# A change to a kernel

A Trainium2 kernel in Tile. Each change is traced through the code before it is run; then its result is given, and at the end why.

## The inputs

From the reference program:

~~~python
D_MODEL = 1024
BATCH = 1
SEQ = 512
DEPTH = 2
D_NSA = 512
D_LRU = 512
D_CONV = 512
D_MIX = D_NSA + D_LRU + D_CONV
HEAD_DIM = 64
N_HEADS = D_NSA // HEAD_DIM
N_KV = 2
N_REP = N_HEADS // N_KV
KV_W = N_KV * HEAD_DIM
L_CMP = 32
S_CMP = 16
CMP_HIDDEN = 256
L_SLC = 64
K_SEL = 16
WINDOW = 512
Q_BLOCK = 128
N_BRANCH = 3
ROPE_THETA = 10000.0
LRU_BLOCKS = 8
LRU_BLOCK_W = D_LRU // LRU_BLOCKS
LRU_CONV = 4
LRU_C = 8.0
CONV_K = 31
EPS = 1e-6
NEG = -1e30
FORCE = 1e4
COL_SIZES = (D_NSA, KV_W, KV_W, KV_W, KV_W, KV_W, KV_W, N_HEADS * N_BRANCH,
             D_NSA, D_LRU, D_LRU, D_CONV, D_CONV, D_CONV)
N_IN = D_NSA * 2 + KV_W * 6 + N_HEADS * N_BRANCH + D_LRU * 2 + D_CONV * 3
kernel_name = "hybrid_nsa_rglru_conformer_parallel"
_drawn_inputs = setup_inputs
def setup_inputs(seed: int = 0) -> dict:
    key = jax.random.key(seed)
    ks = jax.random.split(key, 24)
    f32 = jnp.float32
    nrm = lambda k, shape, s: jax.random.normal(k, shape, f32) * s
    u = jax.random.uniform(ks[13], (DEPTH, D_LRU), f32, 0.9, 0.999)
    sg = u ** (1.0 / LRU_C)
    lam = jnp.log(sg / (1.0 - sg))
    return {
        "x": jax.random.normal(ks[0], (BATCH, SEQ, D_MODEL), f32),
        "positions": jnp.broadcast_to(jnp.arange(SEQ, dtype=jnp.int32), (BATCH, SEQ)),
        "norm_g": 1.0 + nrm(ks[1], (DEPTH, D_MODEL), 0.02),
        "w_in": nrm(ks[2], (DEPTH, D_MODEL, N_IN), D_MODEL ** -0.5),
        "b_gate": nrm(ks[3], (DEPTH, N_HEADS * N_BRANCH), 0.02),
        "cmp_pos": nrm(ks[4], (DEPTH, 2, L_CMP, HEAD_DIM), 0.02),
        "cmp_w1": nrm(ks[5], (DEPTH, 2, L_CMP * HEAD_DIM, CMP_HIDDEN), (L_CMP * HEAD_DIM) ** -0.5),
        "cmp_w2": nrm(ks[6], (DEPTH, 2, CMP_HIDDEN, HEAD_DIM), CMP_HIDDEN ** -0.5),
        "lru_conv_w": nrm(ks[7], (DEPTH, LRU_CONV, D_LRU), LRU_CONV ** -0.5),
        "lru_conv_b": nrm(ks[8], (DEPTH, D_LRU), 0.02),
        "lru_w_a": nrm(ks[9], (DEPTH, LRU_BLOCKS, LRU_BLOCK_W, LRU_BLOCK_W), LRU_BLOCK_W ** -0.5),
        "lru_b_a": nrm(ks[10], (DEPTH, D_LRU), 0.02),
        "lru_w_i": nrm(ks[11], (DEPTH, LRU_BLOCKS, LRU_BLOCK_W, LRU_BLOCK_W), LRU_BLOCK_W ** -0.5),
        "lru_b_i": nrm(ks[12], (DEPTH, D_LRU), 0.02),
        "lru_lam": lam,
        "conv_dw_w": nrm(ks[14], (DEPTH, CONV_K, D_CONV), CONV_K ** -0.5),
        "conv_dw_b": nrm(ks[15], (DEPTH, D_CONV), 0.02),
        "conv_ln_g": 1.0 + nrm(ks[16], (DEPTH, D_CONV), 0.02),
        "conv_ln_b": nrm(ks[17], (DEPTH, D_CONV), 0.02),
        "conv_w_pw2": nrm(ks[18], (DEPTH, D_CONV, D_CONV), D_CONV ** -0.5),
        "w_out": nrm(ks[19], (DEPTH, D_MIX, D_MODEL), D_MIX ** -0.5),
        "final_g": 1.0 + nrm(ks[20], (D_MODEL,), 0.02),
    }
def setup_inputs(seed=0):
    import zlib
    import numpy as np
    out = dict(_drawn_inputs(seed))
    spreads = {}
    factors = {'norm_g': 4.4,
     'b_gate': 8.0,
     'cmp_pos': 8.0,
     'lru_b_a': 22.215,
     'lru_b_i': 8.0,
     'conv_dw_b': 4.775,
     'conv_ln_g': 8.0,
     'conv_ln_b': 8.0,
     'final_g': 8.762}
    for name, (base, spread) in spreads.items():
        noise = np.random.default_rng([zlib.crc32(name.encode()), seed]).standard_normal(out[name].shape)
        drawn = base * np.exp(spread * noise) if base else spread * noise
        out[name] = __import__('jax').numpy.asarray(drawn.astype(out[name].dtype))
    for name, factor in factors.items():
        out[name] = (out[name] * factor).astype(out[name].dtype)
    return out
~~~

## The kernel

This version passes the check below. Parts that the changes do not touch are left out, as marked.

~~~python
from contextlib import ExitStack
from types import SimpleNamespace
import concourse.bass as bass
import concourse.tile as tile
from concourse import mybir
from concourse._compat import with_exitstack
F32 = mybir.dt.float32
F32R = mybir.dt.float32r
BF16 = mybir.dt.bfloat16
I32 = mybir.dt.int32
AF = mybir.ActivationFunctionType
OP = mybir.AluOpType
AX = mybir.AxisListType
T = 512
DM = 1024
DEPTH = 2
NIN = 4376
EPS = 1e-6
BIG = 1e30
COL = dict(q=0, k_c=512, v_c=640, k_s=768, v_s=896, k_w=1024, v_w=1152, z_nsa=1304, u_lru=1816, z_lru=2328,
           glu_a=2840, glu_b=3352, z_conv=3864)
TWO_PI = 6.283185307179586
def split_two_pi():
    import numpy as np
    parts, rest = [], TWO_PI
    for _ in range(3):
        m = np.float32(rest)
        bits = np.array([m], np.float32).view(np.uint32) & np.uint32(0xFFFFF000)
        p = float(bits.view(np.float32)[0])
        parts.append(p)
        rest -= p
    return parts
LAST_ROWS = "s10 c s00 r30 s01 r20 d r10 t00 o0 t01 s11 v00 v01 r21 L N2 t10 W t11 r31 N3 o1 v10 v11 T2 r11 N1 r01 " \
            "T3 r00 N0 V2 T1 V3 T0 V1 V0"
START = "q3 c3 e3 p30 p31 q2 c2 w0 e2 t30 p20 t31 q1 p21 c1 w1 e1 t20 p10 t21 q0 p11 c0 w2 e0 t10 p00 t11 p01 t00 t01"
@with_exitstack
def tile_hybrid_trunk(ctx, tc, x_in, positions, norm_g, w_in, b_gate, cmp_pos, cmp_w1, cmp_w2, lru_conv_w,
                      lru_conv_b, lru_w_a, lru_b_a, lru_w_i, lru_b_i, lru_lam, conv_dw_w, conv_dw_b, conv_ln_g,
                      conv_ln_b, conv_w_pw2, w_out, final_g, inv_freq, out):
    nc = tc.nc
    ctx.enter_context(nc.allow_non_contiguous_dma(reason="small parameter vectors"))
    V, S, G, PE, SP = nc.vector, nc.scalar, nc.gpsimd, nc.tensor, nc.sync
    const = ctx.enter_context(tc.tile_pool(name="const", bufs=1))
    main = ctx.enter_context(tc.tile_pool(name="main", bufs=1))
    wpool = ctx.enter_context(tc.tile_pool(name="wpool", bufs=2))
    work = ctx.enter_context(tc.tile_pool(name="work", bufs=2))
    psum = ctx.enter_context(tc.tile_pool(name="psum", bufs=2, space=bass.MemoryType.PSUM))
    TAGS = dict(h=4, p=10, P=4, t=16)
    def big(name, dt=F32, tag="t"):
        return main.tile([128, 512], dt, name=name, tag=tag, bufs=TAGS[tag])
    def pair(name, dt=F32):
        return main.tile([128, 2, 512], dt, name=name, tag="p", bufs=TAGS["p"])
    def quad(name):
        return main.tile([128, 4, 512], F32R, name=name, tag="h", bufs=TAGS["h"])
    ident = const.tile([128, 128], F32, name="ident")
    identb = const.tile([128, 128], BF16, name="identb")
    zeros, one = (lambda z: (z[:, :192], z[0:1, 384:]))(big("zeros"))
    ones = const.tile([128, 1], F32, name="ones")
    mask = const.tile([128, 512], BF16, name="mask")
    maskb = mask[:, 384:]
    cmask = const.tile([128, 4, 32], BF16, name="cmask")
    seen = const.tile([128, 1], F32, name="seen")
# ... lines 63 to 65 left out
    power = const.tile([128, 1], F32, name="power")
# ... lines 67 to 76 left out
    fold = const.tile([124, 2, 32], F32, name="fold")
# ... lines 78 to 82 left out
    vcz = const.tile([128, 2, 2, 64], F32R, name="vcz")
    G.memset(vcz.bitcast(F32), 0.0)
    saved = [tc.dram_tile([128, 2, 512], F32, name=f"xs{t}") for t in range(4)]
    def load_x(l, X, order):
        for t in order:
            X[t] = pair(f"x{t}")
            SP.dma_start(out=X[t], in_=saved[t] if l else x_in[0, t * 128:(t + 1) * 128, :].rearrange(
                "p (a c) -> p a c", a=2))
        return X
    ctab = const.tile([128, 512], F32, name="ctab")
    stab = const.tile([128, 512], F32, name="stab")
    def rope_tables():
        c1, c2, c3 = split_two_pi()
        inv = const.tile([128, 2], F32, name="inv")
        SP.dma_start(out=inv, in_=inv_freq)
        pi = big("pi", I32)
        SP.dma_start(out=pi, in_=bass.AP(tensor=positions.tensor, offset=positions.offset, ap=[[0, 128], [1, 512]]))
        ang = big("ang")
        V.tensor_copy(ang, pi)
        V.tensor_scalar(ang, ang, inv[:, 0:1], None, op0=OP.mult)
        ki = big("ki", I32)
        V.tensor_scalar(ki, ang, 1.0 / TWO_PI, None, op0=OP.mult)
        kf = big("kf")
        V.tensor_copy(kf, ki)
        khi = big("khi", I32)
        V.tensor_scalar(khi, ki, 12, 12, op0=OP.arith_shift_right, op1=OP.arith_shift_left)
        kh = big("kh")
        V.tensor_copy(kh, khi)
        kl = big("kl")
        V.tensor_tensor(kl, kf, kh, op=OP.subtract)
        for c in (c1, c2, c3):
            for k in (kh, kl):
                V.scalar_tensor_tensor(ang, k, -c, ang, op0=OP.mult, op1=OP.add)
        V.tensor_scalar(ang, ang, 3.1415925, -3.1415925, op0=OP.min, op1=OP.max)
        S.activation(stab, ang, AF.Sin)
        V.tensor_scalar(stab, stab, inv[:, 1:2], None, op0=OP.mult)
        S.activation(ctab, ang, AF.Sin, scale=0.5)
        V.tensor_tensor(ctab, ctab, ctab, op=OP.mult)
        V.tensor_scalar(ctab, ctab, -2.0, 1.0, op0=OP.mult, op1=OP.add)
    def cast(out, in_):
        S.copy(out, in_)
    def lower(out, in_, hi, eng=None):
        (eng or V).tensor_tensor(out, in_, hi.bitcast(F32), op=OP.subtract)
    def raw_tile():
        return wpool.tile([128, 2048], F32, name="raw", tag="raw", bufs=2)
    def w_cols(l, *cols, rows=(0, 8)):
        k0, nk = rows
        n = sum(c[1] for c in cols)
        r = raw_tile()[:, :nk * n].rearrange("p (k c) -> p k c", k=nk)
        o = 0
        for c, m in cols:
            SP.dma_start(out=r[:, :, o:o + m],
                         in_=w_in[l, k0 * 128:(k0 + nk) * 128, c:c + m].rearrange("(k p) c -> p k c", p=128))
            o += m
        return r
    def w_tiles(l, name):
        for a in range(2):
            r = w_cols(l, (COL[name] + a * 256, 256))
            for i in range(2):
                yield w_pair(r, i * 128)
    def w_split(src, into=None):
        if into:
            hi, lo = into
        else:
            hi = wpool.tile([128, 1024], F32R, name="whi", tag="whi", bufs=3)
            lo = wpool.tile([128, 1024], F32R, name="wlo", tag="wlo", bufs=3)
            hi, lo = (w.rearrange("p (k c) -> p k c", k=src.shape[1]) for w in (hi, lo))
        cast(hi, src)
        lower(lo, src, hi)
        return hi, lo
    def w_pair(r, c0):
        parts = w_split(r[:, :, c0:c0 + 128])
        return [[part[:, k, :] for k in range(8)] for part in parts]
    turn = [0]
    def acc(wide=False):
        turn[0] += 1
        if wide and turn[0] % 2:
            return psum.tile([128, 512], F32, name="acc", tag="ps", bufs=3)
        return psum.tile([128, 512], F32, name="acc", tag="acc", bufs=2)
    def proj(Hh, Hl, w):
        p = acc(True)
        hi, lo = w
        n = 0
        for k in range(8):
            for w, h in ((hi, Hh), (hi, Hl), (lo, Hh)):
                PE.matmul(p, w[k], h[k], start=n == 0, stop=n == 23)
                n += 1
        return p
    def root_seed(y, v4):
        s = work.tile([128, 2], F32, name="nw", tag="nw", bufs=4)
        G.tensor_tensor(y, v4, power, op=OP.pow)
        V.tensor_scalar(s[:, 0:1], v4, -1.0, None, op0=OP.mult)
        return s
    def root_step(y, s):
        V.scalar_tensor_tensor(s[:, 1:2], y, s[:, 0:1], y, op0=OP.mult, op1=OP.mult)
        V.scalar_tensor_tensor(y, s[:, 1:2], 3.0, y, op0=OP.add, op1=OP.mult)
    def rsqrt(y, v4):
        root_step(y, root_seed(y, v4))
    def rms_norm(x, gb, name, last=False):
        y = pair(name)
        ss = work.tile([128, 4], F32, name="ss", tag="ss", bufs=4)
# ... lines 184 to 196 left out
    def load_g(ap):
        g = pair("g")
        SP.dma_start(out=g, in_=bass.AP(tensor=ap.tensor, offset=ap.offset, ap=[[0, 128], [512, 2], [1, 512]]))
        return g
    def opening(l, X):
# ... lines 202 to 204 left out
        WV, wv, hs, ss, sd = [None] * 8, [], {}, {}, {}
        def load_wv(*rows):
            wv.append(w_cols(l, (COL["v_s"], 128), (COL["v_w"], 152), rows=rows))
        def load_bg():
            o.bg = work.tile([128, 24], F32, name="bg", tag="bg", bufs=1)
            SP.dma_start(out=o.bg, in_=bass.AP(tensor=b_gate.tensor, offset=b_gate[l].offset, ap=[[0, 128], [1, 24]]))
        def loads():
            load_wv(0, 6)
            load_wv(6, 2)
            o.gb = load_g(norm_g[l])
            load_bg()
        def turned(t, n):
            p = psum.tile([128, 4, 128], F32, name="pt", tag="tr", bufs=2)
            for k in range(4):
                PE.transpose(p[:, k, :], hs[t][:, n, k * 128:(k + 1) * 128], ident)
            sl = slice(t * 128, (t + 1) * 128)
            o.last = [S.copy(H2[0][n][:, :, sl], p),
                      V.tensor_tensor(H2[1][n][:, :, sl], p, H2[0][n][:, :, sl].bitcast(F32), op=OP.subtract)]
        def value_weights(j):
            n = 3 if j < 2 else 2
            src = wv[j][:, :n] if len(wv) == 3 else wv[j // 2][:, 3 * j % 6:3 * j % 6 + n, :]
            hi, lo = (main.tile([128, 4 if j == 2 else 2, 512], F32R, name="wv",
                                tag=(f"kh{j}", f"kl{j}")[w] if j < 2 else f"qs{w}", bufs=1) for w in range(2))
            hi, lo = (w.rearrange("p a b -> p (a b)")[:, :n * 280].rearrange("p (k c) -> p k c", k=n) for w in (hi, lo))
            cast(hi, src)
            lower(lo, src, hi)
            WV[3 * j:3 * j + n] = [(hi[:, k], lo[:, k]) for k in range(n)]
        def norm(t):
            SP.dma_start(out=saved[t], in_=X[t])
            hs[t] = rms_norm(X[t], o.gb, "hnat", t == 0)
        def values(t):
            p = acc()
            sl = slice(t * 128, (t + 1) * 128)
            m = 0
            for k in range(8):
                for w, h in ((WV[k][0], o.Hh), (WV[k][0], o.Hl), (WV[k][1], o.Hh)):
                    PE.matmul(p[:, 0:280], h[k][:, sl], w, start=m == 0, stop=m == 23)
                    m += 1
            v = main.tile([128, 4, 2, 64], F32R, name="vv", tag="vv", bufs=4)
            pv = p[:, 0:256].rearrange("p (b d) -> p b d", b=4)
            S.copy(v[:, :, 0, :], pv)
            V.tensor_tensor(v[:, :, 1, :], pv, v[:, :, 0, :].bitcast(F32), op=OP.subtract)
            o.VV[t] = v
            gt = main.tile([128, 24], F32, name="gt", tag="gt", bufs=4)
            V.tensor_tensor(gt, p[:, 256:280], o.bg, op=OP.add)
            S.activation(gt, gt, AF.Tanh, scale=0.5)
            V.tensor_scalar(gt, gt, 0.5, 0.5, op0=OP.mult, op1=OP.add)
            o.GT[t] = gt
        def turned_tile(t):
            for n in range(2):
                turned(t, n)
        def weights():
            for j in range(3):
                value_weights(j)
# ... lines 259 to 270 left out
        gp = [psum.tile([128, 512], F32, name="acc", tag="ps", bufs=3) for n in range(2)]
        for n in range(2):
            PE.matmul(gp[n], one, grow[:, n * 512:(n + 1) * 512], start=True, stop=True)
        def squares(t):
            hs[t] = pair("hnat")
            ss[t] = work.tile([128, 4], F32, name="ss", tag="ss", bufs=4)
            S.activation(hs[t], X[t], AF.Square, accum_out=ss[t][:, 0:1])
        def seed(t):
            V.tensor_scalar(ss[t][:, 3:4], ss[t][:, 0:1], 4.0 / DM, 4.0 * EPS, op0=OP.mult, op1=OP.add)
            sd[t] = root_seed(ss[t][:, 2:3], ss[t][:, 3:4])
        def product(t, n):
            V.scalar_tensor_tensor(hs[t][:, n], X[t][:, n], ss[t][:, 2:3], gp[n], op0=OP.mult, op1=OP.mult)
        steps = dict(q=squares, c=seed, e=lambda t: root_step(ss[t][:, 2:3], sd[t]), p=product, t=turned, w=value_weights)
        with tc.manual_schedule(engines={mybir.EngineType.Activation, mybir.EngineType.DVE}):
            for step in START.split():
                steps[step[0]](*map(int, step[1:]))
        for t in (3, 2, 1, 0):
            values(t)
        return o
    def layer(l, X, o):
        Hh, Hl, VV, GT = o.Hh, o.Hl, o.VV, o.GT
        def chan(name, src2d, n):
            t = main.tile([128, 4, n], F32, name=name, tag=name, bufs=1)
            nat = big("nat")
            SP.dma_start(out=nat[:n], in_=src2d)
            p = psum.tile([128, 4, 32], F32, name="pt", tag="tr", bufs=2)
            for ct in range(4):
                PE.transpose(p[:, ct, :n], nat[:n, ct * 128:(ct + 1) * 128], ident[:n, :n])
            V.tensor_copy(t, p[:, :, :n])
            return t
        dww = chan("dww", conv_dw_w[l], 31)
        V.tensor_scalar(dww, dww, 0.5, None, op0=OP.mult)
        prm = main.tile([128, 4, 16], F32, name="prm", tag="prm", bufs=1)
        nat = big("nat")
        for i, a in enumerate((conv_dw_b, conv_ln_g, conv_ln_b, lru_conv_b, lru_b_a, lru_b_i, lru_lam)):
            SP.dma_start(out=nat[i:i + 1], in_=a[l:l + 1, :])
        SP.dma_start(out=nat[7:11], in_=lru_conv_w[l])
        pp = psum.tile([128, 4, 32], F32, name="pt", tag="tr", bufs=2)
        for ct in range(4):
            PE.transpose(pp[:, ct, :11], nat[:11, ct * 128:(ct + 1) * 128], ident[:11, :11])
        V.tensor_copy(prm[:, :, :11], pp[:, :, :11])
        DWB, LNG, LNB, LCB, LBA, LBI, LAM, LCW, CA, CN, HBA, HBI = 0, 1, 2, 3, 4, 5, 6, 7, 11, 12, 13, 14
        sp = work.tile([128, 4, 6], F32, name="sp", tag="sp", bufs=1)
        lam = prm[:, :, LAM]
        V.tensor_scalar(sp[:, :, 0], lam, -1.0, None, op0=OP.mult)
        V.tensor_tensor(sp[:, :, 1], lam, sp[:, :, 0], op=OP.min)
        S.activation(sp[:, :, 1], sp[:, :, 1], AF.Exp)
        V.tensor_scalar(sp[:, :, 2], sp[:, :, 1], 2.0, None, op0=OP.add)
        V.reciprocal(sp[:, :, 2], sp[:, :, 2])
        V.tensor_tensor(sp[:, :, 1], sp[:, :, 1], sp[:, :, 2], op=OP.mult)
        V.tensor_tensor(sp[:, :, 2], sp[:, :, 1], sp[:, :, 1], op=OP.mult)
        V.tensor_scalar(sp[:, :, 3], sp[:, :, 2], 1.0 / 17, None, op0=OP.mult)
        for c in (15, 13, 11, 9, 7, 5, 3):
            V.scalar_tensor_tensor(sp[:, :, 3], sp[:, :, 3], 1.0 / c, sp[:, :, 2], op0=OP.add, op1=OP.mult)
        V.scalar_tensor_tensor(sp[:, :, 3], sp[:, :, 3], 1.0, sp[:, :, 1], op0=OP.add, op1=OP.mult)
        V.tensor_scalar(sp[:, :, 4], sp[:, :, 0], 0.0, None, op0=OP.max)
        V.scalar_tensor_tensor(sp[:, :, 5], sp[:, :, 3], 2.0, sp[:, :, 4], op0=OP.mult, op1=OP.add)
        V.tensor_scalar(prm[:, :, CA], sp[:, :, 5], -4.0, None, op0=OP.mult)
        V.tensor_scalar(prm[:, :, CN], sp[:, :, 5], 4.0, None, op0=OP.mult)
        SG, CONV, KV, KH, KL, XC, R, IG, HL, QS, ZN, ML32, ZC, NT, SW, ML, MC = ([] for _ in range(17))
        MN = {}
        wab = []
        def conv_taps(ct, taps):
            u, a = CONV[ct]
            for j in taps:
                s = 30 - j
                V.scalar_tensor_tensor(a[:, s:], u[:, :T - s], dww[:, ct, j:j + 1], a[:, s:], op0=OP.mult, op1=OP.add)
        def halves(p, u, us, scale):
            S.activation(u, p, AF.Copy, scale=scale)
            for b in range(4):
                c = b ^ 1
                S.copy(us[b * 32:b * 32 + 32], u[c * 32:c * 32 + 32])
            V.tensor_tensor(u, u, ctab, op=OP.mult)
        def rope_pair(r, scale):
            u, us = pair("ru"), pair("rs")
            for i in range(2):
                halves(proj(Hh, Hl, w_pair(r, i * 128)), u[:, i], us[:, i], scale)
            V.tensor_tensor(us, us, stab.unsqueeze(1).to_broadcast([128, 2, 512]), op=OP.mult)
            V.tensor_tensor(u, u, us, op=OP.add)
            return u, us
        def split_pair(u, us):
            cast(us.bitcast(F32R), u)
            V.tensor_tensor(u.bitcast(F32R), u, us, op=OP.subtract)
            return us, u
        def out_weights(kt0, n, pairs=False):
            r = raw_tile().rearrange("p (k c) -> p k c", k=4)
            SP.dma_start(out=r, in_=w_out[l, kt0 * 128:(kt0 + 4) * 128, n * 512:(n + 1) * 512]
                         .rearrange("(k p) c -> p k c", p=128))
            W = []
            for k in (0, 2):
                hi, lo = w_split(r[:, k:k + 2], [pair("ow", F32R) for _ in range(2)] if pairs and k else None)
                W += [(hi[:, i], lo[:, i]) for i in range(2)]
            return W
        def out_rows(X, t, n, W, M):
            p = acc()
            mh, ml = M
            m = 0
            for k in range(4):
                for w, h in ((W[k][0], mh), (W[k][0], ml), (W[k][1], mh)):
                    PE.matmul(p, h[:, k], w, start=m == 0, stop=m == 11)
                    m += 1
            V.tensor_tensor(X[t][:, n], X[t][:, n], p, op=OP.add)
        def out_proj(X, kt0, M):
            for n in range(2):
                W = out_weights(kt0, n)
                for t in (3, 2, 1, 0):
                    out_rows(X, t, n, W, [m[:, :, t * 128:(t + 1) * 128] for m in M])
        KC = main.tile([128, 2, 2, 32], F32R, name="kc", tag="kc", bufs=1)
        KCH, KCL = KC[:, 0], KC[:, 1]
        def do_glu():
            wb, wa = w_tiles(l, "glu_b"), w_tiles(l, "glu_a")
            for c0 in range(0, 4, 2):
                for ct in (c0, c0 + 1):
                    p = proj(Hh, Hl, next(wb))
                    sg = big(f"sg{ct}")
                    S.activation(sg, p, AF.Tanh, scale=0.5)
                    SG.append(sg)
                for ct in (c0, c0 + 1):
                    p = proj(Hh, Hl, next(wa))
                    u = SG[ct]
                    V.scalar_tensor_tensor(u, u, 1.0, p, op0=OP.add, op1=OP.mult)
                    a = big(f"cv{ct}")
                    S.activation(a, u, AF.Identity, scale=dww[:, ct, 30:31], bias=prm[:, ct, DWB:DWB + 1])
                    CONV.append((u, a))
        KR, QR = [], []
        def do_k():
            KR.append(rope_pair(w_cols(l, (COL["k_s"], 128), (COL["k_w"], 128)), 1.0))
        def do_ks():
            hi, lo = split_pair(*KR[0])
            KH[:] = [main.tile([128, 2, 512], F32R, name=f"KH{g}", tag=f"kh{g}", bufs=1) for g in range(2)]
            KL[:] = [main.tile([128, 2, 512], F32R, name=f"KL{g}", tag=f"kl{g}", bufs=1) for g in range(2)]
            for g in range(2):
                for o in range(2):
                    SP.dma_start(out=KH[g][o * 64:o * 64 + 64].bitcast(F32), in_=hi[g * 64:g * 64 + 64])
                    SP.dma_start(out=KL[g][o * 64:o * 64 + 64].bitcast(F32), in_=lo[g * 64:g * 64 + 64])
        def do_kv():
            r = w_cols(l, (COL["k_c"], 256))
            for c in range(2):
# ... lines 409 to 411 left out
                if c == 0:
# ... lines 413 to 415 left out
                    V.tensor_tensor(dv, *(x.rearrange("p (m s) -> p m s", s=2) for x in (u, us)), op=OP.add)
                else:
                    S.copy(dv, p.rearrange("p (m s) -> p m s", s=2))
                KV.append(d)
        def do_lru_w():
            wab[:] = [big(f"wab{i}").rearrange("p (c j) -> p c j", c=4) for i in range(2)]
            for i, w in enumerate((lru_w_a, lru_w_i)):
                G.memset(wab[i], 0.0)
                for s in range(2):
                    SP.dma_start(out=wab[i][s * 64:s * 64 + 64, :, s * 64:s * 64 + 64],
                                 in_=w[l].rearrange("(c s) i j -> s i c j", s=2)[s])
        def u_lru(ct, w):
            p = proj(Hh, Hl, w)
            u = big("lu")
            S.copy(u, p)
            xc = big(f"xc{ct}")
            S.activation(xc, p, AF.Identity, scale=prm[:, ct, LCW + 3:LCW + 4], bias=prm[:, ct, LCB:LCB + 1])
            for j in range(3):
                s = 3 - j
                V.scalar_tensor_tensor(xc[:, s:], u[:, :T - s], prm[:, ct, LCW + j:LCW + j + 1], xc[:, s:],
                                       op0=OP.mult, op1=OP.add)
            XC.append(xc)
        def do_q():
            QS[:] = [main.tile([128, 4, 512], F32R, name=f"QS{o}", tag=f"qs{o}", bufs=1) for o in range(2)]
            for a in range(2):
                QR.append(rope_pair(w_cols(l, (COL["q"] + a * 256, 256)), -0.125))
        def do_qs(a):
            hi, lo = split_pair(*QR[a])
            for o in range(2):
                for part, half in ((hi, o), (lo, 1 - o)):
                    SP.dma_start(out=QS[o][half * 64:half * 64 + 64, a * 2:a * 2 + 2].bitcast(F32),
                                 in_=part[o * 64:o * 64 + 64])
        RP, GP = [], []
        def gate(ct):
            if ct == 0:
                V.tensor_scalar(prm[:, :, HBA:HBA + 2], prm[:, :, LBA:LBA + 2], 0.5, None, op0=OP.mult)
            if ct % 2 == 0:
                RP.append(pair("rr"))
                GP.append(pair("rg"))
            r, ig = RP[-1][:, ct % 2], GP[-1][:, ct % 2]
            p = acc()
            PE.matmul(p, wab[0][:, ct, :], XC[ct], start=True, stop=True)
            S.activation(r, p, AF.Tanh, scale=0.5, bias=prm[:, ct, HBA:HBA + 1])
            p = acc()
            PE.matmul(p, wab[1][:, ct, :], XC[ct], start=True, stop=True)
            S.activation(ig, p, AF.Tanh, scale=0.5, bias=prm[:, ct, HBI:HBI + 1])
            V.scalar_tensor_tensor(ig, ig, 1.0, XC[ct], op0=OP.add, op1=OP.mult)
# ... lines 463 to 466 left out
            V.scalar_tensor_tensor(r, sq, 1.0, r, op0=OP.add, op1=OP.mult)
            R.append(r)
            IG.append(ig)
        def do_scan():
            for ct in range(4):
                V.scalar_tensor_tensor(IG[ct], IG[ct], 0.5, R[ct], op0=OP.mult, op1=OP.mult)
                V.tensor_tensor_scan(XC[ct], XC[ct], IG[ct], 0.0, op0=OP.mult, op1=OP.add)
                HL.append(XC[ct])
        def z_nsa():
            for ct, w in enumerate(w_tiles(l, "z_nsa")):
                p = proj(Hh, Hl, w)
                if ct % 2 == 0:
                    ZN.append(pair("zn"))
                z = ZN[-1][:, ct % 2]
                S.activation(z, p, AF.Tanh, scale=0.5)
                V.scalar_tensor_tensor(z, z, 1.0, p, op0=OP.add, op1=OP.mult)
                yield
        def do_u_lru():
            for ct, w in enumerate(w_tiles(l, "u_lru")):
                u_lru(ct, w)
                if ct >= 2:
                    gate(ct - 2)
            for ct in range(4 - 2, 4):
                gate(ct)
            with tc.manual_schedule(engines={mybir.EngineType.Activation}):
                for rp in RP:
                    S.activation(rp, rp, AF.Sqrt)
        def z_lru():
            for ct, w in enumerate(w_tiles(l, "z_lru")):
                p = proj(Hh, Hl, w)
                z = big("z")
                S.activation(z, p, AF.Tanh, scale=0.5)
                V.scalar_tensor_tensor(z, z, 1.0, p, op0=OP.add, op1=OP.mult)
                V.scalar_tensor_tensor(HL[ct], z, 0.5, HL[ct], op0=OP.mult, op1=OP.mult)
                ML32.append(HL[ct])
                yield
        def do_z_conv():
            for ct, w in enumerate(w_tiles(l, "z_conv")):
                p = proj(Hh, Hl, w)
                z = big("zc")
                S.activation(z, p, AF.Tanh, scale=0.5)
                V.scalar_tensor_tensor(z, z, 1.0, p, op0=OP.add, op1=OP.mult)
                ZC.append(z)
        CMP = {}
        def do_prep(c):
            pos = work.tile([16, 128], F32, name="pos", tag="oe", bufs=1)
            SP.dma_start(out=pos, in_=cmp_pos[l, c].rearrange("(j s) d -> j (s d)", s=2))
            pt = psum.tile([128, 16], F32, name="pt", tag="tr", bufs=2)
            PE.transpose(pt, pos, ident[:16, :16])
            posT = work.tile([128, 16], F32, name="posT", tag="posT", bufs=1)
# ... lines 517 to 522 left out
            for hf in range(2):
# ... lines 524 to 528 left out
                M = pair("cMs", F32R).rearrange("p a b -> p (a b)")[:, :992].rearrange("p (j n) -> p j n", j=8)
# ... lines 530 to 532 left out
        def do_main(c, between):
# ... lines 534 to 536 left out
            ph = psum.tile([128, 256], F32, name="pt", tag="tr", bufs=2)
            for hf in range(2):
# ... lines 539 to 542 left out
                M = CMP[c, hf]
                for a in range(2):
                    hi, lo = w_split(r[:, 4 * a:4 * a + 4, :])
                    for k in range(4):
                        j = 4 * a + k
                        for w in (hi, lo):
                            PE.matmul(ph[:124], M[:, j], w[:, k], start=hf == 0 and j == 0 and w is hi,
                                      stop=hf == 1 and j == 7 and w is lo)
            hs = big("hs")[:124, :256]
            S.copy(hs, ph[:124])
            ph = psum.tile([128, 2, 64], F32, name="pt", tag="tr", bufs=2)
            for a in range(2):
                PE.matmul(ph[:, a], hs[:, a * 128:a * 128 + 128], fold.rearrange("p g n -> p (g n)"), start=True,
                          stop=True)
            hid = work.tile([128, 2, 64], F32, name="hid", tag="m")
            S.activation(hid, ph, AF.Tanh, scale=0.5)
            V.scalar_tensor_tensor(hid, hid, 1.0, ph, op0=OP.add, op1=OP.mult)
            if c == 0:
                pk = psum.tile([128, 2, 32], F32, name="pt", tag="tr", bufs=2)
                for a in range(2):
                    PE.matmul(pk.rearrange("p g n -> p (g n)"), w2[:, a].rearrange("p o d -> p (o d)"), hid[:, a, :],
                              start=a == 0, stop=a == 1)
                S.activation(KCH, pk, AF.Copy, scale=0.5)
                V.scalar_tensor_tensor(KCL, pk, 0.5, KCH.bitcast(F32), op0=OP.mult, op1=OP.subtract)
            else:
                pk = psum.tile([64, 64], F32, name="pt", tag="tr", bufs=2)
                for a in range(2):
                    PE.matmul(pk, hid[:, a, :], w2[:, a, 0, :], start=a == 0, stop=a == 1)
                for g in range(2):
                    b = slice(g * 32, g * 32 + 32)
# ... lines 573 to 576 left out
        def do_conv():
            for ct in range(4):
                conv_taps(ct, range(30))
        def do_ml():
            ML[:] = [quad("mlh"), quad("mll")]
            for ct in range(4):
                cast(ML[0][:, ct], ML32[ct])
                lower(ML[1][:, ct], ML32[ct], ML[0][:, ct])
        def do_ln():
            for t in range(4):
                p = psum.tile([128, 512], F32, name="pt", tag="tr", bufs=2)
                for ct in range(4):
                    PE.transpose(p[:, ct * 128:(ct + 1) * 128], CONV[ct][1][:, t * 128:(t + 1) * 128], ident)
                st = work.tile([128, 6], F32, name="st", tag="st")
                mv = work.tile([128, 4], F32, name="mv", tag="mv")
                V.bn_stats(st, p)
                V.bn_aggr(mv[:, 0:2], st)
                V.tensor_scalar(mv[:, 1:2], mv[:, 1:2], 4.0, 4.0 * EPS, op0=OP.mult, op1=OP.add)
                rsqrt(mv[:, 2:3], mv[:, 1:2])
                nt = big("nt")
                V.scalar_tensor_tensor(mv[:, 3:4], mv[:, 0:1], -1.0, mv[:, 2:3], op0=OP.mult, op1=OP.mult)
                S.activation(nt, p, AF.Identity, scale=mv[:, 2:3], bias=mv[:, 3:4])
                NT.append(nt)
            SWP = [[pair(f"sw{w}", F32R) for _ in range(2)] for w in range(2)]
            SW[:] = [[SWP[w][ct // 2][:, ct % 2] for w in range(2)] for ct in range(4)]
            for ct in range(4):
                p = psum.tile([128, 512], F32, name="pt", tag="tr", bufs=2)
                for t in range(4):
                    PE.transpose(p[:, t * 128:(t + 1) * 128], NT[t][:, ct * 128:(ct + 1) * 128], ident)
                y = big("y")
                s = big("s")
                S.activation(y, p, AF.Identity, scale=prm[:, ct, LNG:LNG + 1], bias=prm[:, ct, LNB:LNB + 1])
                S.activation(s, y, AF.Tanh, scale=0.5)
                V.scalar_tensor_tensor(s, s, 1.0, y, op0=OP.add, op1=OP.mult)
                cast(SW[ct][0], s)
                lower(SW[ct][1], s, SW[ct][0])
        def do_pw2():
            MC[:] = [quad("mch"), quad("mcl")]
            pw = None
            for ct in range(4):
                if ct % 2 == 0:
                    pw = [None] * 4
                    for a in range(2):
                        pwa = big("pwr").rearrange("p (k c) -> p k c", k=2)
                        SP.dma_start(out=pwa, in_=conv_w_pw2[l, a * 256:(a + 1) * 256, ct * 128:ct * 128 + 256]
                                     .rearrange("(k p) c -> p k c", p=128))
                        hi, lo = w_split(pwa, [big("pw", F32R).rearrange("p (k c) -> p k c", k=2) for _ in range(2)])
                        for k in range(2):
                            pw[a * 2 + k] = (hi[:, k], lo[:, k])
                p = acc()
                cs = slice((ct % 2) * 128, (ct % 2) * 128 + 128)
                m = 0
                for k in range(4):
                    for w, h in ((pw[k][0], SW[k][0]), (pw[k][0], SW[k][1]), (pw[k][1], SW[k][0])):
                        PE.matmul(p, w[:, cs], h, start=m == 0, stop=m == 11)
                        m += 1
                V.scalar_tensor_tensor(ZC[ct], ZC[ct], 0.25, p, op0=OP.mult, op1=OP.mult)
                cast(MC[0][:, ct], ZC[ct])
                lower(MC[1][:, ct], ZC[ct], MC[0][:, ct])
        def do_attn():
            GA = [GT[i].rearrange("p (h b) -> p h b", b=3) for i in range(4)]
            def compressed_weights(i):
                gates = GA[i]
                qs = slice(i * 128, (i + 1) * 128)
                pc = psum.tile([128, 4, 2, 2, 32], F32, name="pt", tag="tr", bufs=2)
                for h in range(8):
                    r, g = h % 4, h // 4
                    PE.matmul(pc[:, r, g], QS[h % 2][:, h // 2, qs], KC[:, :, g, :], start=h == 0, stop=False)
                pc = pc.rearrange("p r g w n -> p (r g) w n")
                PE.matmul(pc[:, :, 0, :], identb, cmask[:, i, :].unsqueeze(1).to_broadcast([128, 8, 32]), start=False,
                          stop=True)
                cs = work.tile([128, 8, 32], F32, name="cs", tag="cp")
                S.copy(cs, pc[:, :, 1, :])
                V.tensor_tensor(cs, pc[:, :, 0, :], cs, op=OP.add)
                sm = work.tile([128, 3, 8], F32, name="sm", tag="sm", bufs=4)
                V.tensor_reduce(sm[:, 0, :], cs, axis=AX.X, op=OP.min)
                cp = work.tile([128, 8, 32], F32, name="cp", tag="cp")
                G.tensor_tensor(cs, cs, sm[:, 0, :].unsqueeze(2).to_broadcast([128, 8, 32]), op=OP.subtract)
                S.activation(cp, cs, AF.Exp, scale=-1.0)
                V.tensor_reduce(sm[:, 1, :], cp, axis=AX.X, op=OP.add)
                V.reciprocal(sm[:, 2, :], sm[:, 1, :])
                rg = sm[:, 2, :].rearrange("p (r g) -> p r g", g=2)
                V.tensor_tensor(rg, rg, gates[:, :, 0].rearrange("p (g r) -> p r g", g=2), op=OP.mult)
                if i == 0:
                    V.tensor_scalar(sm[:, 2, :], sm[:, 2, :], seen, None, op0=OP.mult)
                V.tensor_tensor(cp, cp, sm[:, 2, :].unsqueeze(2).to_broadcast([128, 8, 32]), op=OP.mult)
                return cp
            def turned_compressed(cp):
                pt = psum.tile([128, 2, 128], F32, name="pt", tag="tr", bufs=2)
                for a in range(2):
                    PE.transpose(pt[:, a, :], cp[:, 4 * a:4 * a + 4, :].rearrange("p h n -> p (h n)"), ident)
                CT = big("ct", F32R).rearrange("p (a s q) -> p a s q", a=2, s=2)
                ch = work.tile([128, 2, 128], F32R, name="ch", tag="m")
                dn, up = slice(0, 64), slice(64, 128)
                S.copy(CT[dn, :, 0], pt[dn])
                S.copy(ch[up], pt[up])
                S.copy(CT[dn, :, 1], pt[up])
                V.tensor_tensor(CT[up, :, 0], pt[dn], CT[dn, :, 0].bitcast(F32), op=OP.subtract)
                V.tensor_tensor(CT[up, :, 1], pt[up], ch[up].bitcast(F32), op=OP.subtract)
                return CT
            def weights_of(i, h0, nh, b):
                L, g = (i + 1) * 128, h0 // 4
                qs = slice(i * 128, (i + 1) * 128)
                ps = psum.tile([128, 512], F32, name="ps", tag="ps", bufs=3)
                sc = ps[:, :nh * L].rearrange("p (r k) -> p r k", r=nh)
                for r in range(nh):
                    q = QS[(h0 + r) % 2][:, (h0 + r) // 2, qs]
                    PE.matmul(sc[:, r, :], q, KH[g][:, b, :L], start=r == 0, stop=False)
                    PE.matmul(sc[:, r, :], q, KL[g][:, b, :L], start=False, stop=i > 0 and r == nh - 1)
                hm = work.tile([128, 3, 4], F32, name="hm", tag="hm", bufs=8)
                P = big("P", tag="P")
                if i == 0:
                    PE.matmul(sc, identb, maskb.unsqueeze(1).to_broadcast([128, nh, 128]), start=False, stop=True)
                    V.tensor_reduce(hm[:, 0, :nh], sc, axis=AX.X, op=OP.min)
                for r in range(nh):
                    p = P[:, r * L:(r + 1) * L]
                    if i:
                        V.tensor_tensor_reduce(p, sc[:, r, :], mask[:, 512 - L:], 1.0, BIG, OP.add, OP.min,
                                               hm[:, 0, r:r + 1])
                    S.activation(p, p if i else sc[:, r, :], AF.Exp, scale=-1.0, bias=hm[:, 0, r:r + 1],
                                 accum_out=hm[:, 1, r:r + 1])
                V.reciprocal(hm[:, 2, :nh], hm[:, 1, :nh])
                for r in range(nh):
                    G.tensor_scalar(P[:, r * L:(r + 1) * L], P[:, r * L:(r + 1) * L], hm[:, 2, r:r + 1],
                                    GA[i][:, h0 + r, 1 + b:2 + b], op0=OP.mult, op1=OP.mult)
                return P
            def turned_weights(i, P, nh, dst):
                pt = psum.tile([128, 4, 128], F32, name="pt", tag="tr", bufs=2)
                for kb in range(nh * (i + 1)):
                    PE.transpose(pt[:, kb, :], P[:, kb * 128:(kb + 1) * 128], ident)
                src = pt[:, :nh * (i + 1), :].rearrange("p (r k) q -> p k r q", r=nh)
                S.copy(dst[0], src)
                V.tensor_tensor(dst[1], src, dst[0].bitcast(F32), op=OP.subtract)
            def new_po(g, CT):
                po = psum.tile([128, 512], F32, name="po", tag="po", bufs=1)
                PE.matmul(po, vcz[:, g].rearrange("p o d -> p (o d)"), CT.rearrange("p a s q -> p (a s q)"),
                          start=True, stop=False)
                return po
            def values(po, i, g, b, PT, last):
                for kb in range(i + 1):
                    v = VV[kb][:, 2 * b + g].rearrange("p o d -> p (o d)")
                    for w in range(2):
                        PE.matmul(po, v, PT[w][:, kb].rearrange("p r q -> p (r q)"), start=False,
                                  stop=last and kb == i and w == 1)
            def merged(po, i, g):
                qs = slice(i * 128, (i + 1) * 128)
                po4 = po.rearrange("p (a s q) -> p a s q", a=2, s=2)
                oe = work.tile([128, 2, 128], F32, name="oe", tag="oe", bufs=1)
                m = work.tile([128, 2, 128], F32, name="m", tag="m")
                for s in range(2):
                    mine, other = (slice(x * 64, x * 64 + 64) for x in (s, 1 - s))
                    S.copy(oe[mine], po4[other, :, s, :])
                    V.tensor_tensor(m[mine], po4[mine, :, s, :], oe[mine], op=OP.add)
                V.scalar_tensor_tensor(m, m, 0.5, ZN[g][:, :, qs], op0=OP.mult, op1=OP.mult)
                mh, ml = [w[:, 2 * g:2 * g + 2, :] for w in MN[i]]
                S.copy(mh, m)
                V.tensor_tensor(ml, m, mh.bitcast(F32), op=OP.subtract)
            for i in range(4):
                MN[i] = [None, None]
            def new_mn(i):
                MN[i][:] = [big(f"mn{w}", F32R).rearrange("p (k q) -> p k q", k=4) for w in range(2)]
            for i in (2, 3, 1):
                CT = turned_compressed(compressed_weights(i))
                new_mn(i)
                nh = {1: 2, 2: 1, 3: 1}[i]
                for g in range(2):
                    po = new_po(g, CT)
                    for v0 in range(0, 4, 2):
                        for b in range(2):
                            PT = [pair("pt", F32R).rearrange("p a (k r q) -> p (a k) r q", k=2, r=2) for _ in range(2)]
                            for r0 in range(0, 2, nh):
                                P = weights_of(i, 4 * g + v0 + r0, nh, b)
                                turned_weights(i, P, nh, [PT[w][:, :i + 1, r0:r0 + nh, :] for w in range(2)])
                            values(po[:, v0 * 128:(v0 + 2) * 128], i, g, b, PT, v0 == 2 and b == 1)
                    merged(po, i, g)
            def last_rows(X):
                new_mn(0)
                nxt = opening(l + 1, X) if l + 1 < DEPTH else None
                with tc.manual_schedule(engines={mybir.EngineType.PE}):
                    W, PTS, Ps, PO = {}, {}, {}, {}
                    def soft(g, b):
                        Ps[g, b] = weights_of(0, 4 * g, 4, b)
                    def turn(g, b):
                        PTS[g, b] = [big("pt", F32R).rearrange("p (k r q) -> p k r q", k=1, r=4) for _ in range(2)]
                        turned_weights(0, Ps[g, b], 4, PTS[g, b])
                    def comp():
                        PO["c"] = compressed_weights(0)
                    def turn_comp():
                        PO["c"] = turned_compressed(PO["c"])
                    def open_po(g):
                        PO[g] = new_po(g, PO["c"])
                    def vals(g, b):
                        values(PO[g], 0, g, b, PTS[g, b], b == 1)
                        if b == 1:
                            merged(PO[g], 0, g)
                    def rows(t, n):
                        if n not in W:
                            W[n] = out_weights(0, n, n == 1)
                        out_rows(X, t, n, W[n], MN[t])
                    steps = dict(s=soft, t=turn, c=comp, d=turn_comp, o=open_po, v=vals, r=rows)
                    if nxt:
                        steps |= nxt.steps
                    for step in LAST_ROWS.split():
                        if step[0] in steps:
                            steps[step[0]](*map(int, step[1:]))
                return nxt
            return last_rows
        if l == 0:
            rope_tables()
        do_glu()
        do_q()
        do_kv()
        do_lru_w()
        do_qs(0)
        do_k()
        do_qs(1)
        do_prep(0)
        do_ks()
        do_u_lru()
        do_prep(1)
        do_main(0, z_nsa())
        do_scan()
        do_main(1, z_lru())
        do_ml()
        do_conv()
        X = load_x(l, [None] * 4, range(4))
        do_z_conv()
        do_ln()
        out_proj(X, 4, ML)
        do_pw2()
        last_rows = do_attn()
        out_proj(X, 8, MC)
        return X, last_rows(X)
    X = [None] * 4
    o = opening(0, X)
    for l in range(DEPTH):
        X, o = layer(l, X, o)
    gb = load_g(final_g)
    for t in (2, 3, 1, 0):
        o = rms_norm(X[t], gb, "o", t == 0)
        for c in ((0, 1), (1, 2)) if t == 0 else ((0, 2),):
            SP.dma_start(out=out[0, t * 128:(t + 1) * 128, c[0] * 512:c[1] * 512].rearrange("p (a c) -> p a c", c=512),
                         in_=o[:, c[0]:c[1]])
_INS = ["x", "positions", "norm_g", "w_in", "b_gate", "cmp_pos", "cmp_w1", "cmp_w2", "lru_conv_w", "lru_conv_b",
        "lru_w_a", "lru_b_a", "lru_w_i", "lru_b_i", "lru_lam", "conv_dw_w", "conv_dw_b", "conv_ln_g", "conv_ln_b",
        "conv_w_pw2", "w_out", "final_g"]
def kernel(**inputs):
    import numpy as np
    import concourse.bacc as bacc
    from concourse.bass_utils import run_bass_kernel_spmd
    nc = bacc.Bacc("TRN2", target_bir_lowering=False, num_devices=1)
    arrays, args = {}, []
    for name in _INS:
        a = np.ascontiguousarray(inputs[name])
        arrays[f"in_{name}_dram"] = a
        args.append(nc.dram_tensor(f"in_{name}_dram", a.shape, mybir.dt.from_np(a.dtype), kind="ExternalInput").ap())
    freq = (10000.0 ** (-np.arange(0, 64, 2, dtype=np.float64) / 64)).astype(np.float32)
    sign = np.repeat(np.array([-1, 1, -1, 1], np.float32), 32)
    arrays["inv_freq_dram"] = np.stack([np.tile(freq, 4), sign], axis=1).copy()
    args.append(nc.dram_tensor("inv_freq_dram", (128, 2), F32, kind="ExternalInput").ap())
    args.append(nc.dram_tensor("out_0_dram", (1, T, DM), F32, kind="ExternalOutput").ap())
    with tile.TileContext(nc) as tc:
        tile_hybrid_trunk(tc, *args)
    r = run_bass_kernel_spmd(nc, [arrays], core_ids=[0])
    return r.results[0]["out_0_dram"]
~~~

## The check

Each version is built for the chip and then run in the instruction-level simulator with its race detector on. The run must end, and the outputs must be finite and agree with the reference within bounds. A version can fail by a data race, a semaphore race, a deadlock, NaN or inf, wrong values, a read of memory that it has not written, or a refusal by the build. The simulator fills memory that was never written with NaN and refuses most reads of bytes that still belong to an earlier tile. Tile gives a tile its slot at its first write; tiles of one tag take their slots in the order in which the code first writes them, while other ready work may be reordered; a deadlock over slots is found when the kernel is built.

## Change 1, to the kernel above

~~~diff
--- before.py
+++ after.py
@@ -1,4 +1,5 @@
 from contextlib import ExitStack
+from itertools import chain
 from types import SimpleNamespace
 import concourse.bass as bass
 import concourse.tile as tile
@@ -30,8 +31,10 @@
         parts.append(p)
         rest -= p
     return parts
-LAST_ROWS = "s10 c s00 r30 s01 r20 d r10 t00 o0 t01 s11 v00 v01 r21 L N2 t10 W t11 r31 N3 o1 v10 v11 T2 r11 N1 r01 " \
-            "T3 r00 N0 V2 T1 V3 T0 V1 V0"
+ROWS = "r20 r30 L r21 N2 W r31 N3 r10"
+AHEAD = 3
+FILL = {2: 2.5, 3: 2.5, 1: 5, 0: 9}
+LAST = "T2 r11 N1 v T3 r01 r00 N0 V2 T1 V3 T0 V1 V0"
 START = "q3 c3 e3 p30 p31 q2 c2 w0 e2 t30 p20 t31 q1 p21 c1 w1 e1 t20 p10 t21 q0 p11 c0 w2 e0 t10 p00 t11 p01 t00 t01"
 @with_exitstack
 def tile_hybrid_trunk(ctx, tc, x_in, positions, norm_g, w_in, b_gate, cmp_pos, cmp_w1, cmp_w2, lru_conv_w,
@@ -369,12 +372,15 @@
                 for w, h in ((W[k][0], mh), (W[k][0], ml), (W[k][1], mh)):
                     PE.matmul(p, h[:, k], w, start=m == 0, stop=m == 11)
                     m += 1
+                    if m < 12:
+                        yield
             V.tensor_tensor(X[t][:, n], X[t][:, n], p, op=OP.add)
+            yield
         def out_proj(X, kt0, M):
             for n in range(2):
                 W = out_weights(kt0, n)
                 for t in (3, 2, 1, 0):
-                    out_rows(X, t, n, W, [m[:, :, t * 128:(t + 1) * 128] for m in M])
+                    yield from out_rows(X, t, n, W, [m[:, :, t * 128:(t + 1) * 128] for m in M])
         KC = main.tile([128, 2, 2, 32], F32R, name="kc", tag="kc", bufs=1)
         KCH, KCL = KC[:, 0], KC[:, 1]
         def do_glu():
@@ -633,7 +639,8 @@
                 V.scalar_tensor_tensor(ZC[ct], ZC[ct], 0.25, p, op0=OP.mult, op1=OP.mult)
                 cast(MC[0][:, ct], ZC[ct])
                 lower(MC[1][:, ct], ZC[ct], MC[0][:, ct])
-        def do_attn():
+                yield
+        def do_attn(X):
             GA = [GT[i].rearrange("p (h b) -> p h b", b=3) for i in range(4)]
             def compressed_weights(i):
                 gates = GA[i]
@@ -735,52 +742,77 @@
                 MN[i] = [None, None]
             def new_mn(i):
                 MN[i][:] = [big(f"mn{w}", F32R).rearrange("p (k q) -> p k q", k=4) for w in range(2)]
-            for i in (2, 3, 1):
-                CT = turned_compressed(compressed_weights(i))
-                new_mn(i)
-                nh = {1: 2, 2: 1, 3: 1}[i]
-                for g in range(2):
-                    po = new_po(g, CT)
-                    for v0 in range(0, 4, 2):
-                        for b in range(2):
-                            PT = [pair("pt", F32R).rearrange("p a (k r q) -> p (a k) r q", k=2, r=2) for _ in range(2)]
-                            for r0 in range(0, 2, nh):
-                                P = weights_of(i, 4 * g + v0 + r0, nh, b)
-                                turned_weights(i, P, nh, [PT[w][:, :i + 1, r0:r0 + nh, :] for w in range(2)])
-                            values(po[:, v0 * 128:(v0 + 2) * 128], i, g, b, PT, v0 == 2 and b == 1)
-                    merged(po, i, g)
-            def last_rows(X):
-                new_mn(0)
-                nxt = opening(l + 1, X) if l + 1 < DEPTH else None
-                with tc.manual_schedule(engines={mybir.EngineType.PE}):
-                    W, PTS, Ps, PO = {}, {}, {}, {}
-                    def soft(g, b):
-                        Ps[g, b] = weights_of(0, 4 * g, 4, b)
-                    def turn(g, b):
-                        PTS[g, b] = [big("pt", F32R).rearrange("p (k r q) -> p k r q", k=1, r=4) for _ in range(2)]
-                        turned_weights(0, Ps[g, b], 4, PTS[g, b])
-                    def comp():
-                        PO["c"] = compressed_weights(0)
-                    def turn_comp():
-                        PO["c"] = turned_compressed(PO["c"])
-                    def open_po(g):
-                        PO[g] = new_po(g, PO["c"])
-                    def vals(g, b):
-                        values(PO[g], 0, g, b, PTS[g, b], b == 1)
-                        if b == 1:
-                            merged(PO[g], 0, g)
-                    def rows(t, n):
-                        if n not in W:
-                            W[n] = out_weights(0, n, n == 1)
-                        out_rows(X, t, n, W[n], MN[t])
-                    steps = dict(s=soft, t=turn, c=comp, d=turn_comp, o=open_po, v=vals, r=rows)
-                    if nxt:
-                        steps |= nxt.steps
-                    for step in LAST_ROWS.split():
-                        if step[0] in steps:
-                            steps[step[0]](*map(int, step[1:]))
-                return nxt
-            return last_rows
+            nh = {0: 4, 1: 2, 2: 1, 3: 1}
+            Ps, PTS, CP, CT, PO, W, waiting = {}, {}, {}, {}, {}, {}, []
+            nxt = opening(l + 1, X) if l + 1 < DEPTH else None
+            def soft(i, g, v0, b, r0):
+                Ps[i, g, v0, b, r0] = weights_of(i, 4 * g + v0 + r0, nh[i], b)
+            def turn(i, g, v0, b, r0):
+                if r0 == 0:
+                    if i == 0:
+                        PTS[i, g, v0, b] = [big("pt", F32R).rearrange("p (k r q) -> p k r q", k=1, r=4)
+                                            for _ in range(2)]
+                    else:
+                        PTS[i, g, v0, b] = [pair("pt", F32R).rearrange("p a (k r q) -> p (a k) r q", k=2, r=2)
+                                            for _ in range(2)]
+                    waiting.append((i, g, v0, b))
+                PT = PTS[i, g, v0, b]
+                turned_weights(i, Ps[i, g, v0, b, r0], nh[i], [w[:, :i + 1, r0:r0 + nh[i], :] for w in PT])
+            def vals():
+                i, g, v0, b = waiting.pop(0)
+                n = max(nh[i], 2)
+                if v0 == b == 0:
+                    PO[g] = new_po(g, CT[i])
+                last = v0 + n == 4 and b == 1
+                values(PO[g][:, v0 * 128:(v0 + n) * 128], i, g, b, PTS[i, g, v0, b], last)
+                if last:
+                    merged(PO[g], i, g)
+            def rows(t, n):
+                if n not in W:
+                    W[n] = out_weights(0, n, n == 1)
+                return out_rows(X, t, n, W[n], MN[t])
+            def steps(work):
+                for step in work.split():
+                    if step == "v":
+                        vals()
+                    elif step[0] == "r":
+                        yield from rows(*map(int, step[1:]))
+                    elif nxt:
+                        nxt.steps[step[0]](*map(int, step[1:]))
+            U = [(i, g, v0, b, r0) for i in (2, 3, 1, 0) for g in range(2) for v0 in range(0, 4, max(nh[i], 2))
+                 for b in range(2) for r0 in range(0, max(nh[i], 2), nh[i])]
+            begin = {i: [u[0] for u in U].index(i) for i in range(4)}
+            with tc.manual_schedule(engines={mybir.EngineType.PE}):
+                pw2 = do_pw2()
+                CP[2] = compressed_weights(2)
+                for k in range(AHEAD):
+                    new_mn(2) if k == 0 else None
+                    soft(*U[k])
+                    next(pw2)
+                CT[2] = turned_compressed(CP[2])
+                for _ in pw2:
+                    pass
+                filling = chain(out_proj(X, 8, MC), steps(ROWS))
+                due = 0
+                for k, u in enumerate(U):
+                    if k + AHEAD < len(U):
+                        soft(*U[k + AHEAD])
+                    for i in (3, 1, 0):
+                        if k == begin[i] - 6:
+                            CP[i] = compressed_weights(i)
+                        if k == begin[i] - 3:
+                            CT[i] = turned_compressed(CP[i])
+                            new_mn(i)
+                    turn(*u)
+                    due += FILL[u[0]]
+                    while due >= 1:
+                        next(filling, None)
+                        due -= 1
+                    if u[4] + nh[u[0]] >= 2 and len(waiting) > 1:
+                        vals()
+                for _ in chain(filling, steps(LAST)):
+                    pass
+            return nxt
         if l == 0:
             rope_tables()
         do_glu()
@@ -802,11 +834,9 @@
         X = load_x(l, [None] * 4, range(4))
         do_z_conv()
         do_ln()
-        out_proj(X, 4, ML)
-        do_pw2()
-        last_rows = do_attn()
-        out_proj(X, 8, MC)
-        return X, last_rows(X)
+        for _ in out_proj(X, 4, ML):
+            pass
+        return X, do_attn(X)
     X = [None] * 4
     o = opening(0, X)
     for l in range(DEPTH):
~~~

### Trace

1. The diff in order.
 - Imports: `chain` is added, pure Python.
 - Constants: `LAST_ROWS` becomes `ROWS`, `AHEAD`, `FILL` and `LAST`. This moves `L` ahead of `r21` (tags `p`, `raw`).
 - `out_rows` and `out_proj`: now generators, same matmuls into `acc` (2 banks).
 - `do_pw2`: yields once per `ct`.
 - `do_attn(X)`: one software pipeline with PE in manual order. It touches `ps`, `tr`, `po`, `acc`, `P`, `hm`, `sm`, `p`, `t`, `h` and `raw`.
 - Driver: `out_proj(X, 4, ML)` is drained, `do_attn(X)` called.

2. Generators. Is any one created but never run? `pw2` is advanced three times, then drained. `out_proj(X, 4, ML)` is drained in the driver. The rest sits in `filling`, drained by `chain(filling, steps(LAST))`. `MC[:] = [...]` runs at the first `next(pw2)`, but `out_proj(X, 8, MC)` receives the same list object and iterates it later. Nothing is lost.

3. Unit list. `nh = {0:4,1:2,2:1,3:1}`. i=2 gives 2·2·2·2 = 16 units (0..15), i=3 gives 16 (16..31), i=1 gives 8 (32..39), i=0 gives 4 (40..43). So `begin` is 0, 16, 32, 40. `CP[3]` comes at 10, `CT[3]` at 13; `CP[1]` at 26, `CT[1]` at 29; `CP[0]` at 34, `CT[0]` at 37. `new_po` for i=3 is called by the `vals` of the item starting at unit 16, after `CT[3]` exists. Could `new_mn(0)` at 37 disturb pending merges? `MN[i]` is indexed per i, so no.

4. `vals` lag. An item is appended at r0 == 0 and popped once a second is waiting, so it lags by one item. For i=1 each unit is an item. Unit 39: waiting = [38, 39], 38 is popped. Unit 40: turn gives [39, 40], then filling runs, then 39 is popped. After unit 43, one item remains, and the single `v` in `LAST` takes it, before `r01 r00`. `po` has one slot: item 39 ends with `merged(PO[1],1,1)` before unit 41 pops item 40 and opens a new `po`. Ordered.

5. Filling count. `out_rows` yields 11 times for m<12 plus once at the end: 12. `out_proj` is 96; `ROWS` has five `r` steps, 60; total 156. `FILL` gives 16·2.5 + 16·2.5 + 8·5 + 4·9 = 156. Boundaries: 80 after unit 31, 100 after unit 35, 120 after unit 39, 129 after unit 40.
 - Calls 97..108 are `r20` (starts in unit 35); `MN[2]` is merged by then.
 - 109..120 are `r30` (from unit 37); i=3's last item was popped in unit 32.
 - 121 resumes past `r30`, runs `L`, then starts `r21`; 121..132 are `r21`.
 - 133 runs `N2`, `W`, and starts `r31`; 145 runs `N3` and starts `r10` in unit 42, after item 39's merge in unit 40. Row inputs exist in time.

6. Tag `raw`, 2 slots. Now `L` writes two raw tiles through `load_wv` before `r21` asks for a third in `out_weights(0, 1, True)`. Does that third wait forever? The two are released by the casts in `W`, which come later in the code but on ACT and DVE, not manually ordered here. Those casts need `kh*`, `kl*`, `qs*` slots, whose last readers are the softs; the last, `soft(*U[43])`, is traced at k=40 before filling, and `compressed_weights(0)` at k=34. No reader is behind `r21` on PE, so the casts can be hoisted. This does not close a cycle by itself.

7. Tag `t`, 16 slots. Late peak: `mn` 8, `ct` up to 2, i=0 `pt` 2 per item with two or three items: 14 to 16. Fits. Tag `h`: ML 2 and MC 2; the new H tiles are first written at `T2`, after all `out_proj` reads.

8. Tag `p`, 10 slots. Live at `pw2`: X 4, `zn` 2, `sw` 4 = 10. `sw` is released once `pw2` is drained, before the first `pt`. During i=2, 3, 1: X 4, `zn` 2, two waiting items of `pt` 4 = 10, with a new item's first write following the pop on PE. Fits exactly.

9. Tag `p` in unit 40, layer 0, where `nxt` exists. Who holds slots when call 121 runs?
 - `x0..x3`: 4. `X[t][:, n]` still receives `r21`, `r31`, `r10`, ...
 - `zn`: 2. `merged` reads `ZN[g]` for i=0 at items 41 and 43.
 - `pt` of item 39: 2 (i=1 takes the `pair` branch). Read by `values` in the `vals()` at the end of unit 40, after filling.
 - `g` from `load_g(norm_g[l])` in `loads`: 1, needed until the last `N` step.
 - `ow` from `[pair("ow", F32R) for _ in range(2)] if pairs and k`: 2.
 The sum is 11, against `p=10`. Item 38's pair went at unit 39 and i=0's `pt` uses `big`, so nothing else can be counted out. The `steps` dictionary of `nxt` is left out; `L` as `loads` is the reading that gives `norm` its `o.gb`.

10. Is the eleventh merely late? `g`, then `ow` hi, take slots 9 and 10 in write order; `ow` lo must wait. The earliest releasable pair is item 39's `pt`, after its PE matmuls. In unit 40 calls 121..129 issue nine matmuls of `r21`, m = 0..8. m=6, 7, 8 belong to k=2: `(W[2][0], mh)`, `(W[2][0], ml)`, `(W[2][1], mh)`. `W[2][1]` is `lo[:, 0]` of the `ow` pair. So matmul m=8 needs `ow` lo, and stands before `values(39)` on PE, whose order is fixed by `tc.manual_schedule(engines={mybir.EngineType.PE})`.

11. Other exits from that cycle: X is released only by adds and norms that follow `r21`; `zn` needs `merged` for i=0, later on PE; `g` needs the norms, and `N2` needs `r21` finished; `ow` hi is read by later matmuls of `r21` itself. All of them lie behind m=8. The old string ran `r21` and `L` with `big` `pt` tiles only: X 4, `zn` 2, `ow` 2, `g` 1, `hnat` 1 = 10. In layer 1 there is no `g`, so 10 suffices; layer 0 is the one that blocks.

12. Weighing. Python order, row readiness, `po`, `raw` and `t` close. The `p` tag in unit 40 of layer 0 asks for 11 live pairs, and the fixed PE order puts the reader of the eleventh ahead of the only release. This depends on no timing, so the forecast is a slot deadlock found at build. The remaining doubt is the unprinted part of `opening`.

Verdict before the run: it deadlocks (chance of passing: 10 in 100).

### Result

The version deadlocked.

~~~text
DeadlockException: Deadlock detected!
Tile raw_4206 (needed by I-4207, InstDMACopy from kernel.py::137) is waiting for a slot of tag 'raw' (without tag= or offset=, a tile's tag is its name) of pool 'wpool' (bufs=2); all of that tag's slots are held by raw_3679, raw_4142.
Tile ow_3686 (needed by I-3688, InstTensorTensor from kernel.py::128) is waiting for a slot of tag 'p' of pool 'main' (bufs=10); all of that tag's slots are held by g_3675, ow_3685, pt_3619, pt_3620, x0_1864, x1_1866, x2_1868, x3_1870, zn_1354, zn_1445.
Tile whi_4144 (needed by I-4146, InstTensorCopy from kernel.py::126) is waiting for a slot of tag 'whi' (without tag= or offset=, a tile's tag is its name) of pool 'wpool' (bufs=3); all of that tag's slots are held by whi_3443, whi_3447, whi_3681.
If the tiles on a line above must be live at the same time, raise bufs= for their tag or give some of them another tag.
  line 868, in kernel: with tile.TileContext(nc) as tc:
~~~

## Trying a fix

Steps 9 and 10 found this fault. `ow_3686` is the `lo` pair of `r21`, the eleventh claim on tag `p`; `g_3675` from `L` holds the slot it lacks, and `pt_3619` and `pt_3620` are item 39's. Restoring `r21` before `L` delays `g` beyond that item's `values`.

~~~diff
--- before.py
+++ after.py
@@ -32,5 +32,5 @@
         rest -= p
     return parts
-ROWS = "r20 r30 L r21 N2 W r31 N3 r10"
+ROWS = "r20 r30 r21 L N2 W r31 N3 r10"
 AHEAD = 3
 FILL = {2: 2.5, 3: 2.5, 1: 5, 0: 9}
~~~

In unit 40 tag `p` now holds four `x`, two `zn`, two `pt` and two `ow`: ten. `L` runs at call 133 in unit 41, once item 39 is popped; `g` and the first `hnat` reach ten again. The second `hnat` can take the slot of `x2`, last read in `N2`, so its slot waits for no later PE step. `N1` counts eight. The risk is in the unprinted steps of `opening` and in tag `t`, near its sixteen slots. Chance of passing: 85 in 100.

The patched version passed the check.

The run confirms that `r21` before `L` cures the fault: the program's order changes and no check is touched. The patched version was not run on a chip. It gives up only the earlier place of `L`; the pipeline stays. Calling `vals()` before the filling loop would by count also serve; no run tested it. The forecast's tag `t` "near its sixteen slots" is false for the printed i=0 tiles, which come to 13.

## Why change 1 failed

A tile gets its slot at its first write, as stated under the check, and one tag's tiles are first written in code order. `tc.manual_schedule` in the code fixes PE order, so a PE instruction must not read a tile whose slot only later PE work frees. Before the change `r21` stood ahead of `L`, the i=1 `pt` pairs had their last readers in the loop traced before `last_rows`, and the i=0 `pt` lay in tag `t`, so tag `p` held no `pt` there. The change keeps the i=0 `pt` in tag `t`, but it runs `L` and `r21` while item 39, the last of i=1, still waits for its `values`.

On a chip. The build stops while the instructions are being ordered, so no program exists and nothing reaches a chip.

The trace in hindsight. Steps 9 and 10 decided it, and the patched version bears them out.

Step 7 is false where it says "two or three items: 14 to 16". `waiting` holds at most two items, and the last `new_po` of i=1 is issued in unit 37, so these tiles come to at most 8 + 1 + 4 = 13. The verdict does not rest on it.

Step 9 read `L` as `loads` although the `steps` dictionary is left out; `g_3675` among the holders supports that. Step 11 counts two `zn` for the old string, but there `v01` stands before `r21` and its `merged` is the last reader of `ZN[0]`, so one `zn` is live and the sum is 9, not 10; the verdict does not rest on it either. Step 6 holds: `raw_3679` is numbered after `g_3675`, so it is the tile of `r21`, and it did get its slot; the `raw` tiles of `L` are not among the holders.

To carry over. When work is interleaved into a pipeline whose PE order is fixed by hand, count the live tiles of each shared tag at the moment each filler first writes one. If the count exceeds `bufs`, check whether the release stands behind a PE instruction that reads the waiting tile.
